# A change to a kernel

A Trainium2 kernel in raw Bass for eight cores. Each change is traced through the code before it is run; then its result is given, and at the end why.

## The inputs

From the reference program:

~~~python
D_MODEL = 1024
BATCH = 8
SEQ = 2048
DEPTH = 1
MLA_HEADS = 8
Q_LORA_RANK = 384
KV_LORA_RANK = 128
QK_NOPE_DIM = 64
QK_ROPE_DIM = 32
V_HEAD_DIM = 64
QK_HEAD_DIM = QK_NOPE_DIM + QK_ROPE_DIM
MLA_WIDTH = MLA_HEADS * V_HEAD_DIM
Q_BLOCK = 128
ROPE_THETA = 10000.0
SGU_GROUPS = 8
SGU_GROUP_DIM = 64
SGU_WIDTH = SGU_GROUPS * SGU_GROUP_DIM
CHUNK = 128
RMS_EPS = 1e-6
LN_EPS = 1e-5
DN_ALPHA = (2.0 * DEPTH) ** 0.25
DN_BETA = (8.0 * DEPTH) ** -0.25
IN_SPLITS = (Q_LORA_RANK, KV_LORA_RANK, QK_ROPE_DIM, MLA_WIDTH,
             SGU_WIDTH, SGU_WIDTH, SGU_WIDTH, D_MODEL, D_MODEL)
IN_WIDTH = sum(IN_SPLITS)
def setup_inputs(seed: int = 0) -> dict:
    key = jax.random.key(seed)
    ks = jax.random.split(key, 17)
    nrm = jax.random.normal
    f32 = jnp.float32
    x = nrm(ks[0], (BATCH, SEQ, D_MODEL), f32)
    offset = jax.random.randint(ks[1], (BATCH, 1), 0, 4096, dtype=jnp.int32)
    positions = (offset + jnp.arange(SEQ, dtype=jnp.int32)[None, :]).astype(jnp.int32)
    w_in = nrm(ks[2], (DEPTH, D_MODEL, IN_WIDTH), f32) * D_MODEL ** -0.5
    b_in = 0.02 * nrm(ks[3], (DEPTH, IN_WIDTH), f32)
    g_q = 1.0 + 0.02 * nrm(ks[4], (DEPTH, Q_LORA_RANK), f32)
    w_uq = nrm(ks[5], (DEPTH, Q_LORA_RANK, MLA_HEADS, QK_HEAD_DIM), f32) * Q_LORA_RANK ** -0.5
    g_kv = 1.0 + 0.02 * nrm(ks[6], (DEPTH, KV_LORA_RANK), f32)
    w_ukv = nrm(ks[7], (DEPTH, KV_LORA_RANK, MLA_HEADS, QK_NOPE_DIM + V_HEAD_DIM), f32) * KV_LORA_RANK ** -0.5
    w_oa = nrm(ks[8], (DEPTH, MLA_WIDTH, D_MODEL), f32) * (MLA_WIDTH ** -0.5 * DN_BETA)
    sgu_ln_g = 1.0 + 0.02 * nrm(ks[9], (DEPTH, SGU_WIDTH), f32)
    sgu_ln_b = 0.02 * nrm(ks[10], (DEPTH, SGU_WIDTH), f32)
    w_s = nrm(ks[11], (DEPTH, SGU_GROUPS, CHUNK, CHUNK), f32) * CHUNK ** -0.5
    b_s = 1.0 + 0.02 * nrm(ks[12], (DEPTH, SGU_GROUPS, CHUNK), f32)
    w_ob = nrm(ks[13], (DEPTH, SGU_WIDTH, D_MODEL), f32) * (SGU_WIDTH ** -0.5 * DN_BETA)
    w_out = nrm(ks[14], (DEPTH, D_MODEL, D_MODEL), f32) * (D_MODEL ** -0.5 * DN_BETA)
    ln_g = 1.0 + 0.02 * nrm(ks[15], (DEPTH, D_MODEL), f32)
    ln_b = 0.02 * nrm(ks[16], (DEPTH, D_MODEL), f32)
    return {"x": x, "positions": positions, "w_in": w_in, "b_in": b_in,
            "g_q": g_q, "w_uq": w_uq, "g_kv": g_kv, "w_ukv": w_ukv, "w_oa": w_oa,
            "sgu_ln_g": sgu_ln_g, "sgu_ln_b": sgu_ln_b, "w_s": w_s, "b_s": b_s,
            "w_ob": w_ob, "w_out": w_out, "ln_g": ln_g, "ln_b": ln_b}
~~~

## The kernel

This version passes the check below. Parts that the changes do not touch are left out, as marked.

~~~python
import math
import numpy as np
import concourse.bass as bass
import concourse.mybir as mybir
from concourse.bass_utils import run_bass_kernel_spmd
from contextlib import ExitStack
F32 = mybir.dt.float32
BF16 = mybir.dt.bfloat16
I32 = mybir.dt.int32
AF = mybir.ActivationFunctionType
ALU = mybir.AluOpType
X = mybir.AxisListType.X
S_ = 2048
D_ = 1024
NT = 4
TC = 512
ALPHA = 2.0 ** 0.25
QSCALE = 96.0 ** -0.5
RMS_EPS = 1e-6
LN_EPS = 1e-5
PI = math.pi
C1 = 6.28125
# ... lines 23 to 31 stand in the diff
    def __init__(self, e):
        self.e = e
        self.at = {}
    def wait_ge(self, sem, value):
# ... lines 36 to 78 stand in the diff
    return plan
def build():
    nc = bass.Bass("TRN2", target_bir_lowering=False)
    def din(name, shape, dt=F32):
        return nc.dram_tensor(name, shape, dt, kind="ExternalInput").ap()
# ... lines 84 to 99 left out
    with ExitStack() as st:
        def sb(name, shape, dt):
            return st.enter_context(nc.sbuf_tensor(name, shape, dt))
        def sem(name):
            return st.enter_context(nc.semaphore(name))
# ... lines 105 to 111 stand in the diff
        wbf = sb("wbf", [128, NRING * 1024], BF16)
# ... lines 113 to 120 stand in the diff
        col = sb("col", [128, 304], F32)
# ... lines 122 to 129 stand in the diff
        qTf = qT[:, :, :].rearrange("p a b -> p (a b)")
        tmpf = tmp[:, :].bitcast(F32)
        early = [wst[0][:, :], wst[1][:, :]] + [t_[:, 4 * k:4 * k + 4, 1536:2048].bitcast(F32)
                                                for t_ in (kT, qT) for k in range(2)]
# ... lines 134 to 140 stand in the diff
        wkv = YB[:, 4608:5632]
        wq = YB[:, 5632:7936].rearrange("p (c n) -> p c n", c=3)
# ... lines 143 to 145 left out
        cqn = [tmp[:, i * 1536:(i + 1) * 1536].rearrange("p (c n) -> p c n", c=3) for i in range(2)]
        ckvn = [tmp[:, 3072 + i * 512:3584 + i * 512] for i in range(2)]
        ang = [tmpf[:, 2048 + i * 512:2560 + i * 512] for i in range(3)]
# ... lines 149 to 158 stand in the diff
        rp = [Rw[:, k, :] for k in range(4)]
        vn = ZA[:, 0:4096].bitcast(BF16).rearrange("k (t f) -> k t f", t=16)
        vt = [ZA[:, 4096 + i * 512:4608 + i * 512] for i in range(4)]
        za = ZA[:, :].rearrange("p (c n) -> p c n", c=4)
        tabK = wbf[64:128, 0:4096].bitcast(F32)
# ... lines 164 to 170 stand in the diff
        TA = [Vp[:, i * 2048:i * 2048 + 1024].bitcast(F32) for i in range(3)]
        TB = [Vp[:, i * 2048 + 1024:i * 2048 + 2048].bitcast(F32) for i in range(3)]
        lnG, lnB = Vp[:, 6144:8192].bitcast(F32), Vp[:, 8192:10240].bitcast(F32)
# ... lines 174 to 177 left out
        def ts(tc):
            return slice(tc * TC, (tc + 1) * TC)
        def ya(p, c):
            at = p * 2048 + c * 512
            return ZA[:, at:at + 256].bitcast(BF16)
# ... lines 183 to 209 stand in the diff
        def piece(src, n, dst, inner):
            pieces.append((src, n, dst, inner))
            return len(pieces)
# ... lines 213 to 225 left out
        NE = len(pieces)
        for k in range(4):
            v_in = piece(w_v[k], 1024, wV[:, 2 * k:2 * k + 2, :], 512)
        g_in = [0] * 36
        def group(i):
# ... lines 231 to 240 left out
        def stage(i):
            return i % NEARLY if i < NE else (i - NE) % 2
        def uses(i):
            return sum(1 for k in range(i + 1) if stage(k) == stage(i))
# ... lines 245 to 260 stand in the diff
                w.wait_ge(p_u if i % 2 else p_zb, 4 * (i // 2) + 4)
            elif i < 12:
                w.wait_ge(p_za, 4 * (i - 8) + 4)
# ... lines 264 to 273 stand in the diff
        def sync(e):
            w = Waits(e)
            def load(i):
                src, n, dst, inner = pieces[i]
                w.wait_ge(g_cast, before(i) + 1)
                if stage(i) >= 2:
                    e.dma_start(out=early[stage(i)][:, 0:n // 256, :],
                                in_=src.rearrange("p (a b) -> p a b", b=256)).then_inc(d_st[stage(i)], 16)
                else:
                    e.dma_start(out=early[stage(i)][:, 0:n], in_=src).then_inc(d_st[stage(i)], 16)
# ... lines 284 to 304 left out
            w.wait_ge(p_ex, 32)
            e.dma_start(out=bvb, in_=b_v.partition_broadcast(128)).then_inc(d_bv, 16)
# ... lines 307 to 315 stand in the diff
                e.dma_start(out=xrow[t % 4], in_=x[t * 128:(t + 1) * 128, :]).then_inc(d_x[t % 4], 16)
            for t in range(4):
# ... lines 318 to 329 left out
        def pool(e):
# ... lines 331 to 347 left out
            def cast_group(i):
                if i >= NRING:
                    group_done(w, i - NRING)
                cast(g_in[i] - 1)
            e.memset(onesb[:], 1.0).then_inc(g_const, 1)
            e.memset(onesf[:], 1.0).then_inc(g_const, 1)
            e.memset(nhalf[:], -0.5).then_inc(g_const, 1)
            e.memset(epsq[:], RMS_EPS).then_inc(g_const, 1)
            for i in range(kv_in + 4):
# ... lines 357 to 364 stand in the diff
                w.wait_ge(v_kpe, 2 * tc + 2)
                e.tensor_tensor(out=kpeb[:, ts(tc)], in0=kt1, in1=kt2, op=ALU.add).then_inc(g_kpe, 1)
            def query_rope(tc):
                w.wait_ge(d_rot, 32 * tc)
                w.wait_ge(v_qx, 4 * tc + 3)
                e.tensor_tensor(out=xr[0], in0=rp[0], in1=rp[1], op=ALU.subtract).then_inc(g_rot, 1)
                w.wait_ge(v_qx, 4 * tc + 4)
# ... lines 372 to 396 left out
            for t in range(16):
# ... lines 398 to 406 left out
                e.tensor_tensor(out=rs, in0=rs, in1=nhalf[:, 0:1], op=ALU.pow).then_inc(g_rs, 1)
            for p in range(4):
                for tc in range(NT):
                    n = 4 * p + tc
                    w.wait_ge(a_zb, n + 1)
                    w.wait_ge(a_u, n + 1)
                    e.tensor_tensor(out=ub[n % 2], in0=ub[n % 2], in1=zb[tc], op=ALU.mult).then_inc(g_uz, 1)
# ... lines 414 to 442 stand in the diff
                for r_ in range(2):
                    if 17 + 3 * m + r_ < 36:
                        cast_group(17 + 3 * m + r_)
# ... lines 446 to 465 left out
        def tensor(e):
# ... lines 467 to 601 left out
            for p in range(4):
                w.wait_ge(g_cast, g_in[8 + p])
                for tc in range(NT):
                    n = 4 * p + tc
                    w.wait_ge(a_za, n - 3)
                    project(ring(8 + p), tc, ps[:, n % 4, :]).then_inc(p_za, 1)
            w.wait_ge(v_mix, 16)
# ... lines 609 to 661 stand in the diff
                for tc in range(NT):
                    it = 4 * m + tc
                    b = 4 * (it % 2)
                    w.wait_ge(g_cast, g_in[12 + 3 * m])
                    w.wait_ge(a_m, 2 * (it - 2) + 1)
                    project(ring(12 + 3 * m), tc, ps[:, b, :]).then_inc(p_ga, 1)
                    w.wait_ge(g_cast, g_in[13 + 3 * m])
                    w.wait_ge(a_m, 2 * (it - 2) + 2)
# ... lines 670 to 676 stand in the diff
                    w.wait_ge(v_yb, 16)
                    w.wait_ge(v_m, 2 * (it - 2) + 2)
                    for p in range(4):
                        i = e.matmul(ps[:, b + 3, :], lhsT=wab[:, 4 + p, :], rhs=ybT[:, p, ts(tc)], start=p == 0, stop=p == 3)
                    i.then_inc(p_ab, 1)
            w.wait_ge(g_cast, o_in[7])
            w.wait_ge(a_m, 64)
            w.wait_ge(v_m, 64)
            for t in range(16):
# ... lines 686 to 692 left out
                i.then_inc(p_o, 1)
        def scalar(e):
            w = Waits(e)
# ... lines 696 to 702 stand in the diff
            def spread_out(k):
                w.wait_ge(p_tab, k + 1)
                dst = (cosT, sinT, tabK)[k // 4][:, ts(k % 4)]
                first = 64 if k >= 8 else 0
                e.activation(out=dst, in_=ps[first:128, 4 + k % 4, :], func=AF.Copy, scale=1.0).then_inc(a_tab, 1)
            for tc in range(NT):
                for g in range(4):
# ... lines 710 to 713 left out
                    e.activation(out=Rw[:, g, :], in_=ps[:, g, :], func=AF.Identity, bias=bm[:, g:g + 1],
                                 scale=1.0).then_inc(a_lat, 1)
                    w.wait_ge(p_sq, 4 * (tc - 1) + g + 1)
                    e.activation(out=SQ[:, g, :], in_=ps[:, g, :], func=AF.Square, bias=bm[:, g:g + 1],
                                 scale=1.0).then_inc(a_lat, 1)
# ... lines 719 to 721 left out
                for k in range(2):
                    w.wait_ge(p_sq, 4 * tc + 3 + k)
                    e.activation(out=SQ[:, k, :], in_=ps[:, 4 + k, :], func=AF.Ln, bias=epsq[:, 0:1],
                                 scale=(1.0 / 384, 1.0 / 128)[k]).then_inc(a_r, 1)
# ... lines 726 to 728 left out
                def query_out(qc):
                    w.wait_ge(g_cast, NE if qc == 3 else 0)
                    for i, row in ((2, 0), (3, 0), (4, 0), (4, 1), (5, 0), (5, 1)):
                        w.wait_ge(p_q, 6 * qc + i + 1)
                        e.activation(out=qT[0:64, 2 * (i - 2) + row, ts(qc)],
                                     in_=ps[64 * row:64 * row + 64, QBANK[i], :], func=AF.Copy, scale=1.0).then_inc(a_qn, 1)
                if tc >= 1:
                    query_out(tc - 1)
                w.wait_ge(g_cast, NE if tc == 3 else 0)
# ... lines 738 to 750 stand in the diff
                    t = s_
                    w.wait_ge(v_v1, t + 1)
# ... lines 753 to 758 left out
            for p in range(4):
                for tc in range(NT):
# ... lines 761 to 763 left out
                    e.activation(out=zb[tc], in_=ps[:, n % 3, :], func=AF.Silu, bias=bm[:, 12 + p:13 + p],
                                 scale=1.0).then_inc(a_zb, 1)
                for tc in range(NT):
# ... lines 767 to 769 left out
                    e.activation(out=ub[n % 2], in_=ps[:, 3 + n % 3, :], func=AF.Gelu_apprx_tanh, bias=bm[:, 8 + p:9 + p],
                                 scale=1.0).then_inc(a_u, 1)
            for p in range(4):
                for tc in range(NT):
                    n = 4 * p + tc
                    w.wait_ge(p_za, n + 1)
# ... lines 776 to 803 stand in the diff
                w.wait_ge(g_add, it - 2)
                w.wait_ge(p_ga, it + 1)
                e.activation(out=TA[it % 3], in_=ps[:, b, :], func=AF.Tanh, bias=bmh[:, 16 + m:17 + m],
                             scale=0.5).then_inc(a_m, 1)
                w.wait_ge(p_gb, it + 1)
                e.activation(out=TB[it % 3], in_=ps[:, b + 1, :], func=AF.Tanh, bias=bmh[:, 24 + m:25 + m],
                             scale=0.5).then_inc(a_m, 1)
            for t in range(17):
# ... lines 812 to 817 left out
                if t >= 1:
# ... lines 819 to 821 left out
                    w.wait_ge(a_sq, t)
                    e.activation(out=rr[(t - 1) % NR], in_=rr[(t - 1) % NR], func=AF.Identity, bias=nmr,
                                 scale=rf).then_inc(a_o, 1)
        def vector(e):
            w = Waits(e)
            n = 0
# ... lines 828 to 840 stand in the diff
                    n = step(e.tensor_scalar(out=A0, in0=A0, scalar1=PI / 2, scalar2=None, op0=ALU.add))
                w.wait_ge(v_rope, n)
                n = step(e.tensor_scalar(out=K0, in0=A0, scalar1=1.0 / (2 * PI), scalar2=ROUND, op0=ALU.mult, op1=ALU.add))
                w.wait_ge(v_rope, n)
                n = step(e.tensor_scalar(out=K0, in0=K0, scalar1=ROUND, scalar2=None, op0=ALU.subtract))
                w.wait_ge(v_rope, n)
# ... lines 847 to 850 left out
                w.wait_ge(v_rope, n)
                n = step(e.tensor_scalar(out=K0, in0=ang[1 + k], scalar1=1.0 / (2 * PI), scalar2=ROUND, op0=ALU.mult,
                                         op1=ALU.add))
                w.wait_ge(v_rope, n)
                n = step(e.tensor_scalar(out=K0, in0=K0, scalar1=ROUND, scalar2=None, op0=ALU.subtract))
# ... lines 856 to 862 stand in the diff
                first = 64 if k >= 8 else 0
                e.tensor_copy(out=dst, in_=ps[first:128, 4 + k % 4, :]).then_inc(v_tab, 1)
            def query_rope(tc):
                w.wait_ge(v_cn, 4 * min(tc + 1, 3) + 4)
# ... lines 867 to 877 left out
            for tc in range(NT):
# ... lines 879 to 881 left out
                e.scalar_tensor_tensor(out=ckvn[tc % 2], in0=Rw[:, 3, :], scalar=gkv, in1=SQ[:, 1, :],
                                       op0=ALU.mult, op1=ALU.mult).then_inc(v_cn, 1)
# ... lines 884 to 890 stand in the diff
                w.wait_ge(v_tab, 6)
                w.wait_ge(g_kpe, tc)
                e.scalar_tensor_tensor(out=kt1, in0=ps[0:32, 6, :], scalar=bk[0:32, :], in1=tabK[0:32, ts(tc)],
# ... lines 894 to 913 stand in the diff
            for g in range(8):
                p = g // 2
                rows = slice((g % 2) * 64, (g % 2) * 64 + 64)
                e.scalar_tensor_tensor(out=bias2[rows, p, :], in0=ps[rows, g // 4, (g % 4) * 128:(g % 4 + 1) * 128],
                                       scalar=sg_b[rows, p:p + 1], in1=bias2[rows, p, :], op0=ALU.mult,
                                       op1=ALU.add).then_inc(v_b2, 1)
# ... lines 920 to 946 left out
            for p in range(4):
                for tc in range(NT):
                    n = 4 * p + tc
                    w.wait_ge(p_mix, n + 1)
                    w.wait_ge(v_yb, n)
                    e.scalar_tensor_tensor(out=mt.rearrange("f (k t) -> f k t", k=4),
                                           in0=ps[:, 6 + tc % 2, :].rearrange("f (k t) -> f k t", k=4), scalar=sg_g[:, p:p + 1],
                                           in1=bias2[:, p:p + 1, :].broadcast_to([128, 4, 128]), op0=ALU.mult,
                                           op1=ALU.add).then_inc(v_mix, 1)
# ... lines 956 to 982 stand in the diff
                w.wait_ge(a_m, 2 * it + 2)
                e.scalar_tensor_tensor(out=TA[it % 3], in0=TA[it % 3], scalar=1.0, in1=ps[:, b + 2, :], op0=ALU.add,
                                       op1=ALU.mult).then_inc(v_m, 1)
                e.scalar_tensor_tensor(out=TB[it % 3], in0=TB[it % 3], scalar=1.0, in1=ps[:, b + 3, :], op0=ALU.add,
                                       op1=ALU.mult).then_inc(v_m, 1)
# ... lines 988 to 1029 left out
def _prep(x, positions, w_in, b_in, g_q, w_uq, g_kv, w_ukv, w_oa, sgu_ln_g, sgu_ln_b, w_s, b_s,
# ... lines 1031 to 1034 left out
    cols = np.r_[0:512, 544:1568, 2080:4640]
# ... lines 1036 to 1045 left out
        for at in (12, 8):
# ... lines 1047 to 1115 left out
~~~

## The check

Each version is built for the chip and then run in the instruction-level simulator with its race detector on. The run must end, and the outputs must be finite and agree with the reference within bounds. A version can fail by a data race, a semaphore race, a deadlock, NaN or inf, wrong values, a read of memory that it has not written, or a refusal by the build. The simulator fills memory that was never written with NaN and refuses most reads of bytes that still belong to an earlier tile.

## Change 1, to the kernel above

~~~diff
--- before.py
+++ after.py
@@ -23,9 +23,9 @@
 C2 = 2.0 * math.pi - 6.28125
 ROUND = 1.5 * 2.0 ** 23
 NEG = -1.0e30
-LAG = 3
-AHEAD = 2
-NP = 5
+LAGP = (5, 4, 3, 3)
+NBANK = 6
+NTR = 12
 NEARLY = 6
 NRING = 5
 class Waits:
@@ -36,43 +36,25 @@
         if value > self.at.get(sem.name, 0):
             self.at[sem.name] = value
             self.e.wait_ge(sem, value)
-UNITS = [(c, h) for c in range(NT) for h in range(8)]
-def unit_groups(c):
-    return [(i, s, 512) for s in range(c) for i in range(2)] + [(0, c, 256), (1, c, 512)]
+ITEMS = [(c, p, t, hh) for c in (3, 2, 1, 0) for p in range(4) for t in range(4 * c, 4 * c + 4) for hh in range(2)]
+def widths(c, t):
+    return [512] * c + [128 * (t % 4 + 1)]
 def attention_plan():
     plan = []
-    count = {"slot": 0, "group": 0}
     pending = []
-    def sweep(u, k):
-        plan.append(("max", u, k, count["group"]))
-        count["group"] += 1
-    def row(u):
-        plan.append(("row", u, count["group"]))
-        count["group"] += 1
+    seg = 0
     def values():
-        u, j, slot = pending.pop(0)
-        plan.append(("pv", u, j, slot))
-        if j == 4 * UNITS[u][0] + 3:
-            plan.append(("norm", u))
-    for u in range(AHEAD):
-        for k in range(len(unit_groups(UNITS[u][0]))):
-            sweep(u, k)
-    row(0)
-    for u, (c, h) in enumerate(UNITS):
-        n = 4 * c + 4
-        ahead = u + AHEAD
-        todo = len(unit_groups(UNITS[ahead][0])) if ahead < len(UNITS) else 0
-        done = 0
-        for j in range(n):
-            plan.append(("s", u, j, count["slot"]))
-            pending.append((u, j, count["slot"]))
-            count["slot"] += 1
-            if j == n // 2 and u + 1 < len(UNITS):
-                row(u + 1)
-            while done < todo * (j + 1) // n:
-                sweep(ahead, done)
-                done += 1
-            if len(pending) > LAG:
+        q = pending.pop(0)
+        plan.append(("pv", q))
+        if q % 2 == 1:
+            plan.append(("norm", q // 2))
+    for i, (c, p, t, hh) in enumerate(ITEMS):
+        for s in range(c + 1):
+            plan.append(("s", i, s, seg))
+            seg += 1
+        if hh == 1:
+            pending.append(i // 2)
+            while len(pending) > LAGP[c]:
                 values()
     while pending:
         values()
@@ -105,7 +87,7 @@
         xTb = sb("xTb", [128, 8, S_], BF16)
         kT = sb("kT", [128, 8, S_], BF16)
         qT = sb("qT", [128, 8, S_], BF16)
-        Vp = sb("Vp", [128, 16 * 768], BF16)
+        Vp = sb("Vp", [128, 12288], BF16)
         ZA = sb("ZA", [128, 8192], F32)
         YB = sb("YB", [128, 4 * S_], BF16)
         wst = [sb("wst%d" % i, [128, 1024], F32) for i in range(2)]
@@ -113,8 +95,7 @@
         tmp = sb("tmp", [128, 7168], BF16)
         identb = sb("identb", [128, 128], BF16)
         onesb = sb("onesb", [128, 128], BF16)
-        maskK = sb("maskK", [128, 128], BF16)
-        maskQ = sb("maskQ", [128, 256], BF16)
+        maskQ = sb("maskQ", [128, 128], BF16)
         onesf = sb("onesf", [128, 128], F32)
         wsb = sb("wsb", [128, 1024], BF16)
         bias2 = sb("bias2", [128, 4, 128], F32)
@@ -122,8 +103,9 @@
         bmh = sb("bmh", [128, 32], F32)
         epsq = sb("epsq", [128, 1], F32)
         nhalf = sb("nhalf", [128, 1], F32)
-        mx = [sb("mx%d" % i, [128, 4, 4], F32) for i in range(3)]
-        nm = [sb("nm%d" % i, [128, 4], F32) for i in range(3)]
+        gqs = sb("gqs", [128, 3], F32)
+        mx = [sb("mx%d" % i, [128, 4], F32) for i in range(4)]
+        nm = [sb("nm%d" % i, [128, 1], F32) for i in range(4)]
         small = sb("small", [128, 48], F32)
         ps = st.enter_context(nc.psum_tensor("ps", [128, 8, 512], F32))
         kTf = kT[:, :, :].rearrange("p a b -> p (a b)")
@@ -134,7 +116,7 @@
         bm, bk, gq, gkv = col[:, 0:32], col[0:64, 32:33], col[:, 33:36], col[:, 36:37]
         sg_g, sg_b, invf = col[:, 37:41], col[:, 41:45], col[:, 45:46]
         spread, spreadC, spreadS = col[:, 48:176], col[:, 176:240], col[:, 240:304]
-        cst = Vp[:, 6144:6144 + 4352].bitcast(F32)
+        cst = Vp[:, 7936:7936 + 4352].bitcast(F32)
         tri01, bsb = cst[:, 512:640], cst[:, 640:1152].rearrange("p (a b) -> p a b", a=4)
         wL = YB[:, 0:4096].rearrange("p (g c n) -> p g c n", g=4, c=8)
         wkpe = YB[:, 4096:4608].rearrange("p (c n) -> p c n", c=8)
@@ -149,10 +131,7 @@
         zb = [tmpf[:, i * 512:(i + 1) * 512] for i in range(4)]
         ub = [tmpf[:, (4 + i) * 512:(5 + i) * 512] for i in range(2)]
         mt = tmpf[:, 3072:3584]
-        PT = [tmp[:, i * 512:(i + 1) * 512] for i in range(NP)]
-        diag = tmp[:, NP * 512:(NP + 1) * 512].rearrange("p (a b) -> p a b", a=4)
-        O2 = [tmp[:, (NP + 1 + 2 * i) * 512:(NP + 3 + 2 * i) * 512].bitcast(F32) for i in range(2)]
-        L2 = [tmp[:, (NP + 5 + 2 * i) * 512:(NP + 7 + 2 * i) * 512].bitcast(F32) for i in range(2)]
+        L2 = [tmp[:, 6144 + i * 512:6656 + i * 512].bitcast(F32) for i in range(2)]
         cosT, sinT = ZA[:, 0:2048], ZA[:, 2048:4096]
         Rw = ZA[:, 4096:6144].rearrange("p (j n) -> p j n", j=4)
         SQ = ZA[:, 6144:8192].rearrange("p (j n) -> p j n", j=4)
@@ -164,7 +143,7 @@
         kt1, kt2 = wbf[0:32, 0:1024].bitcast(F32), wbf[0:32, 1024:2048].bitcast(F32)
         kpeb = wbf[0:32, 2048:4096]
         xr = [wbf[:, 4096 + k * 512:4608 + k * 512] for k in range(2)]
-        V4 = Vp[:, :].rearrange("k (t c) -> k t c", t=16)
+        V4 = Vp[:, 0:8192].rearrange("k (t c) -> k t c", t=16)
         mg = kT
         wOut = qTf[:, 0:8192].rearrange("p (c n) -> p c n", c=8)
         xrow = [qTf[:, 8192 + i * 2048:8192 + (i + 1) * 2048].bitcast(F32) for i in range(4)]
@@ -183,27 +162,28 @@
         def ring(i):
             k = i % NRING
             return wbf[:, k * 1024:(k + 1) * 1024].rearrange("p (c n) -> p c n", c=8)
-        d_pos, d_col, d_cst, d_bv, d_one, d_kpe, d_rot, d_ln = (sem(n) for n in (
-            "d_pos", "d_col", "d_cst", "d_bv", "d_one", "d_kpe", "d_rot", "d_ln"))
+        d_pos, d_col, d_cst, d_bv, d_kpe, d_rot, d_ln = (sem(n) for n in (
+            "d_pos", "d_col", "d_cst", "d_bv", "d_kpe", "d_rot", "d_ln"))
         d_st = [sem("d_st%d" % i) for i in range(NEARLY)]
         d_x = [sem("d_x%d" % i) for i in range(4)]
         d_out = [sem("d_out%d" % i) for i in range(NR)]
+        d_tr = [sem("d_tr%d" % i) for i in range(NTR)]
         g_kpe = sem("g_kpe")
-        g_cast, g_const, g_rot, g_rs, g_vn, g_uz, g_dg, g_ya, g_add, g_ln, g_rf, g_o = (sem(n) for n in (
-            "g_cast", "g_const", "g_rot", "g_rs", "g_vn", "g_uz", "g_dg", "g_ya", "g_add", "g_ln", "g_rf", "g_o"))
+        g_cast, g_const, g_rot, g_rs, g_vn, g_uz, g_ya, g_add, g_ln, g_rf, g_o = (sem(n) for n in (
+            "g_cast", "g_const", "g_rot", "g_rs", "g_vn", "g_uz", "g_ya", "g_add", "g_ln", "g_rf", "g_o"))
         p_tab, a_tab, v_tab = sem("p_tab"), sem("a_tab"), sem("v_tab")
         a_nv = sem("a_nv")
         v_nv = sem("v_nv")
         p_lat, p_sq, p_kpe, p_ex, p_q, p_b2, p_v, p_zb, p_u, p_mix, p_za = (sem(n) for n in (
             "p_lat", "p_sq", "p_kpe", "p_ex", "p_q", "p_b2", "p_v", "p_zb", "p_u", "p_mix", "p_za"))
-        p_max, p_row, p_s, p_pv, p_ga, p_gb, p_ab, p_o = (sem(n) for n in (
-            "p_max", "p_row", "p_s", "p_pv", "p_ga", "p_gb", "p_ab", "p_o"))
+        p_s, p_pv, p_ga, p_gb, p_ab, p_o = (sem(n) for n in (
+            "p_s", "p_pv", "p_ga", "p_gb", "p_ab", "p_o"))
         a_sin, a_lat, a_r, a_k, a_vv, a_qn, a_v, a_zb, a_u, a_za = (sem(n) for n in (
             "a_sin", "a_lat", "a_r", "a_k", "a_vv", "a_qn", "a_v", "a_zb", "a_u", "a_za"))
-        a_row, a_exp, a_ln, a_rd, a_m, a_sq, a_o = (sem(n) for n in (
-            "a_row", "a_exp", "a_ln", "a_rd", "a_m", "a_sq", "a_o"))
-        v_rope, v_one, v_cn, v_kpe, v_k, v_vv, v_qn, v_qx, v_b2 = (sem(n) for n in (
-            "v_rope", "v_one", "v_cn", "v_kpe", "v_k", "v_vv", "v_qn", "v_qx", "v_b2"))
+        a_exp, a_ln, a_rd, a_m, a_sq, a_o = (sem(n) for n in (
+            "a_exp", "a_ln", "a_rd", "a_m", "a_sq", "a_o"))
+        v_rope, v_cn, v_kpe, v_k, v_vv, v_qn, v_qx, v_b2 = (sem(n) for n in (
+            "v_rope", "v_cn", "v_kpe", "v_k", "v_vv", "v_qn", "v_qx", "v_b2"))
         v_v1, v_st, v_ag, v_mix, v_yb, v_max, v_nm, v_o, v_m, v_r, v_mean, v_nmr, v_g = (sem(n) for n in (
             "v_v1", "v_st", "v_ag", "v_mix", "v_yb", "v_max", "v_nm", "v_o", "v_m", "v_r", "v_mean", "v_nmr", "v_g"))
         pieces = []
@@ -245,16 +225,50 @@
         def before(i):
             return max([k for k in range(i) if stage(k) == stage(i)], default=-1)
         plan = attention_plan()
-        NSLOT = sum(1 for s_ in plan if s_[0] == "s")
-        last_slot = {s_[1]: s_[3] for s_ in plan if s_[0] == "s"}
-        max_n = {s_[1:3]: i for i, s_ in enumerate([y for y in plan if y[0] == "max"])}
-        freed = {}
+        NSEG = sum(1 for s_ in plan if s_[0] == "s")
+        NPAIR = len(ITEMS) // 2
+        SHORT = min(i for i, it in enumerate(ITEMS) if it[0] == 0)
+        last_seg = {s_[1]: s_[3] for s_ in plan if s_[0] == "s"}
+        max_n = {s_[3]: i for i, s_ in enumerate([y for y in plan if y[0] == "s" and ITEMS[y[1]][0] > 0])}
+        plan_pair = {}
         for s_ in plan:
-            if s_[0] == "max":
-                freed[s_[3]] = (v_max, max_n[s_[1:3]] + 1)
-            elif s_[0] == "row":
-                freed[s_[2]] = (a_row, s_[1] + 1)
-        NGROUP = len(freed)
+            if s_[0] == "s":
+                newest = s_[1] // 2
+            elif s_[0] == "norm":
+                plan_pair[s_] = newest
+        UNIT = [tmp[:, k * 512:] for k in range(12)] + [wbf[:, k * 512:] for k in range(10)]
+        UNIT += [Vp[:, 8192 + k * 512:] for k in range(8)]
+        UNIT += [wst[k // 4][:, (k % 4) * 256:].bitcast(BF16) for k in range(8)]
+        PLACES = [(0, 12), (12, 22), (22, 30), (30, 34), (34, 38)]
+        P_COUNT = (8, 7, 4, 3)
+        def buffers(c):
+            n = c + 1
+            found = []
+            for lo, hi in PLACES:
+                if c > 0 or (lo, hi) in ((0, 12), (22, 30)):
+                    found += [(k, UNIT[k][:, 0:n * 512]) for k in range(lo, hi - n + 1, n)]
+            return found
+        before_, after_, held_before, held_after = [], [], [], []
+        owner = {}
+        for i, it in enumerate(ITEMS):
+            found = buffers(it[0])
+            k = i - min(j for j, o in enumerate(ITEMS) if o[0] == it[0])
+            np_ = P_COUNT[it[0]]
+            nt_ = min(len(found) - np_, NTR)
+            for kind, (first, view), views, held in (
+                    ("P", found[k % np_], before_, held_before),
+                    ("T", found[np_ + k % nt_], after_, held_after)):
+                units = range(first, first + it[0] + 1)
+                held.append(sorted({owner[u] for u in units if u in owner}))
+                for u in units:
+                    owner[u] = (kind, i)
+                views.append(view)
+        def wait_held(w, held):
+            for kind, k in held:
+                if kind == "P":
+                    w.wait_ge(d_tr[k % NTR], 16 * (k // NTR + 1))
+                else:
+                    w.wait_ge(p_pv, k // 2 + 1)
         QBANK = (0, 1, 2, 3, 7, 2)
         def group_done(w, i):
             if i < 8:
@@ -264,10 +278,9 @@
             else:
                 m, r_ = divmod(i - 12, 3)
                 w.wait_ge((p_ga, p_gb, p_ab)[r_], 4 * m + 4)
-        def heads(u):
-            c, h = UNITS[u]
-            p, hh = divmod(h, 2)
-            return c, h, p, slice(64 * hh, 64 * hh + 64), slice(64 - 64 * hh, 128 - 64 * hh)
+        def half_unit(u):
+            c, p, t, hh = ITEMS[4 * u]
+            return c, p, slice(256 * (u % 2), 256 * (u % 2) + 256), slice(t * 128, t * 128 + 256)
         vstat = [(small[:, i * 6:i * 6 + 6], small[:, 24 + i * 2:26 + i * 2], small[:, 32 + i:33 + i],
                   small[:, 36 + i:37 + i]) for i in range(4)]
         rstat = [[small[:, i * 5 + k:i * 5 + k + 1] for k in range(5)] for i in range(NR)]
@@ -307,9 +320,29 @@
             for i in range(NE + 2, NE + 4):
                 load(i)
             scatter_q(3)
-            for i in range(NE + 4, len(pieces)):
+            first_m = g_in[12] - 1
+            for i in range(NE + 4, first_m):
                 load(i)
-            w.wait_ge(p_pv, NSLOT)
+            w.wait_ge(g_cast, first_m)
+            w.wait_ge(p_za, 16)
+            w.wait_ge(g_uz, 16)
+            w.wait_ge(v_yb, 16)
+            n_piece = first_m
+            for i, (ic, ip, it_, hh) in enumerate(ITEMS):
+                if i >= NTR:
+                    w.wait_ge(p_pv, (i - NTR) // 2 + 1)
+                wait_held(w, held_after[i])
+                w.wait_ge(a_exp, last_seg[i] + 1)
+                width = 128 * (it_ + 1)
+                e.dma_start(out=after_[i][:, 0:width].rearrange("k (b q) -> k b q", q=128), in_=before_[i][:, 0:width],
+                            transpose=True).then_inc(d_tr[i % NTR], 16)
+                if i >= SHORT + 12 and i % 4 == 3:
+                    w.wait_ge(p_pv, SHORT // 2)
+                    load(n_piece)
+                    n_piece += 1
+            for i in range(n_piece, len(pieces)):
+                load(i)
+            w.wait_ge(p_pv, NPAIR)
             e.dma_start(out=lnG, in_=ln_g.partition_broadcast(128)).then_inc(d_ln, 16)
             e.dma_start(out=lnB, in_=ln_b.partition_broadcast(128)).then_inc(d_ln, 16)
             def load_rows(t):
@@ -357,8 +390,7 @@
                 cast(i)
             w.wait_ge(d_cst, 16)
             e.tensor_copy(out=identb[:], in_=cst[:, 0:128]).then_inc(g_const, 1)
-            e.tensor_copy(out=maskK[:], in_=cst[:, 128:256]).then_inc(g_const, 1)
-            e.tensor_copy(out=maskQ[:], in_=cst[:, 256:512]).then_inc(g_const, 1)
+            e.tensor_copy(out=maskQ[:], in_=cst[:, 256:384]).then_inc(g_const, 1)
             for i in range(kv_in + 4, kv_in + 7):
                 cast(i)
             def key_rope(tc):
@@ -414,29 +446,24 @@
                     if tc == 0:
                         cast_group(2 * p + 5)
                 cast_group(2 * p + 6)
-            for i in range(13, 12 + NRING):
+            n_group = 12
+            for s_ in plan:
+                if s_[0] == "norm":
+                    u = s_[1]
+                    ic, p, cols, toks = half_unit(u)
+                    w.wait_ge(a_rd, u + 1)
+                    e.tensor_tensor(out=L2[u % 2], in0=L2[u % 2], in1=za[:, p, toks], op=ALU.mult).then_inc(g_ya, 1)
+                    if 4 * u >= SHORT + 8 and n_group < 12 + NRING:
+                        w.wait_ge(p_pv, SHORT // 2)
+                        cast_group(n_group)
+                        n_group += 1
+            for i in range(n_group, 12 + NRING):
                 cast_group(i)
-            for s_ in plan:
-                if s_[0] == "max" and s_[2] == len(unit_groups(UNITS[s_[1]][0])) - 1:
-                    u = s_[1]
-                    w.wait_ge(v_nm, u + 1)
-                    w.wait_ge(p_row, u)
-                    e.tensor_tensor(out=diag, in0=identb[:, :].unsqueeze(1).broadcast_to([128, 4, 128]),
-                                    in1=nm[u % 3][:, :].unsqueeze(2).broadcast_to([128, 4, 128]),
-                                    op=ALU.mult).then_inc(g_dg, 1)
-                elif s_[0] == "norm" and s_[1] % 2 == 1:
-                    pp = s_[1] // 2
-                    c, h, p, orow, drow = heads(s_[1])
-                    w.wait_ge(a_rd, pp + 1)
-                    e.tensor_tensor(out=L2[pp % 2], in0=L2[pp % 2], in1=za[:, p, ts(c)], op=ALU.mult).then_inc(g_ya, 1)
-                    w.wait_ge(v_o, 2 * pp + 2)
-                    w.wait_ge(g_ya, 2 * pp + 1)
-                    e.tensor_tensor(out=ya(p, c), in0=O2[pp % 2], in1=L2[pp % 2], op=ALU.mult).then_inc(g_ya, 1)
             def add(it):
                 m, tc = divmod(it, NT)
                 w.wait_ge(v_m, 2 * it + 2)
                 e.tensor_tensor(out=mg[:, m, ts(tc)], in0=TA[it % 3], in1=TB[it % 3], op=ALU.add).then_inc(g_add, 1)
-            w.wait_ge(p_s, NSLOT)
+            w.wait_ge(p_s, NSEG)
             for m in range(8):
                 for tc in range(3):
                     add(4 * m + tc)
@@ -609,53 +636,37 @@
             w.wait_ge(a_za, 16)
             w.wait_ge(d_kpe, 64)
             w.wait_ge(d_rot, 128)
-            w.wait_ge(d_one, 16)
-            w.wait_ge(v_one, 2)
             for s_ in plan:
-                u = s_[1]
-                c, h, p, orow, drow = heads(u)
-                if s_[0] == "max":
-                    i, seg, wide = unit_groups(c)[s_[2]]
-                    b = 4 + 2 * (s_[3] % 2)
-                    if s_[3] >= 2:
-                        w.wait_ge(freed[s_[3] - 2][0], freed[s_[3] - 2][1])
+                if s_[0] == "s":
+                    i, s, g = s_[1:]
+                    ic, p, t, hh = ITEMS[i]
+                    h = 2 * p + hh
+                    wide = widths(ic, t)[s]
+                    w.wait_ge(a_exp, g - NBANK + 1)
+                    j = e.matmul(ps[:, g % NBANK, 0:wide], lhsT=qT[0:96, h, t * 128:(t + 1) * 128],
+                                 rhs=kT[0:96, h, s * 512:s * 512 + wide], start=True, stop=s < ic)
+                    if s == ic:
+                        j = e.matmul(ps[:, g % NBANK, wide - 128:wide], lhsT=identb[:, :], rhs=maskQ[:, :], start=False,
+                                     stop=True)
+                    j.then_inc(p_s, 1)
+                elif s_[0] == "pv":
+                    q = s_[1]
+                    ic, p, t, hh = ITEMS[2 * q]
+                    u = q // 2
+                    at = 256 * (u % 2) + 128 * (q % 2)
+                    w.wait_ge(a_ln, u - 1)
+                    w.wait_ge(v_o, u - 1)
                     for k in range(2):
-                        t = 4 * c + 2 * i + k
-                        j = e.matmul(ps[:, b + k, 0:wide], lhsT=qT[0:96, h, t * 128:(t + 1) * 128],
-                                     rhs=kT[0:96, h, seg * 512:seg * 512 + wide], start=True, stop=seg < c)
-                        if seg == c:
-                            at = 256 * i + 128 * k
-                            mw = 256 - 128 * k
-                            j = e.matmul(ps[:, b + k, at:at + mw], lhsT=identb[:, :], rhs=maskQ[:, 0:mw], start=False,
-                                         stop=True)
-                    j.then_inc(p_max, 1)
-                elif s_[0] == "row":
-                    b = 4 + 2 * (s_[2] % 2)
-                    w.wait_ge(freed[s_[2] - 2][0], freed[s_[2] - 2][1])
-                    w.wait_ge(g_dg, u + 1)
-                    e.matmul(ps[:, b, :], lhsT=onesb[:, :], rhs=diag, start=True, stop=True).then_inc(p_row, 1)
-                elif s_[0] == "s":
-                    j, slot = s_[2], s_[3]
-                    c0 = max(0, j - 4 * c) * 128
-                    w.wait_ge(a_row, u + 1)
-                    w.wait_ge(a_exp, slot - 1)
-                    i = e.matmul(ps[:, slot % 2, c0:512], lhsT=kT[0:97, h, j * 128:(j + 1) * 128],
-                                 rhs=qT[0:97, h, c * 512 + c0:(c + 1) * 512], start=True, stop=j < 4 * c)
-                    if j >= 4 * c:
-                        i = e.matmul(ps[:, slot % 2, c0:c0 + 128], lhsT=identb[:, :], rhs=maskK[:, :], start=False, stop=True)
-                    i.then_inc(p_s, 1)
-                elif s_[0] == "pv":
-                    j, slot = s_[2], s_[3]
-                    c0 = max(0, j - 4 * c) * 128
-                    v0 = p * 192 + (h % 2) * 64
-                    if j == 0:
-                        w.wait_ge(v_o, u - 1)
-                        w.wait_ge(a_ln, u - 1)
-                    w.wait_ge(a_exp, slot + 1)
-                    e.matmul(ps[:, 2 + u % 2, c0:512], lhsT=V4[:, j, v0:v0 + 128], rhs=PT[slot % NP][:, c0:512], start=j == 0,
-                             stop=j == 4 * c + 3).then_inc(p_pv, 1)
-            w.wait_ge(v_max, len(max_n))
-            w.wait_ge(a_row, 32)
+                        w.wait_ge(d_tr[(2 * q + k) % NTR], 16 * ((2 * q + k) // NTR + 1))
+                    for j in range(t + 1):
+                        for k in range(2):
+                            e.matmul(ps[64 * k:64 * k + 64, 6, at:at + 128], lhsT=V4[:, j, (2 * p + k) * 64:(2 * p + k) * 64 + 64],
+                                     rhs=after_[2 * q + k][:, j * 128:(j + 1) * 128], start=j == 0, stop=j == t)
+                        for k in range(2):
+                            i = e.matmul(ps[64 * k:64 * k + 64, 7, at:at + 128], lhsT=onesb[:, 0:64],
+                                         rhs=after_[2 * q + k][:, j * 128:(j + 1) * 128], start=j == 0, stop=j == t)
+                    i.then_inc(p_pv, 1)
+            w.wait_ge(a_exp, NSEG)
             w.wait_ge(v_o, 32)
             w.wait_ge(a_ln, 32)
             for m in range(8):
@@ -670,7 +681,6 @@
                     project(ring(13 + 3 * m), tc, ps[:, b + 1, :]).then_inc(p_gb, 1)
                     wab = ring(14 + 3 * m)
                     w.wait_ge(g_cast, g_in[14 + 3 * m])
-                    w.wait_ge(g_ya, 8 * tc + 8)
                     w.wait_ge(v_m, 2 * (it - 2) + 1)
                     for p in range(4):
                         e.matmul(ps[:, b + 2, :], lhsT=wab[:, p, :], rhs=ya(p, tc), start=p == 0, stop=p == 3)
@@ -696,7 +706,7 @@
             e.dma_start(out=ang[2].bitcast(I32), in_=pos).then_inc(d_pos, 16)
             e.dma_start(out=col[:], in_=columns).then_inc(d_col, 16)
             for k in range(2):
-                w.wait_ge(v_rope, (9, 17)[k])
+                w.wait_ge(v_rope, (10, 18)[k])
                 e.activation(out=ang[1 + k], in_=ang[1 + k], func=AF.Sin, scale=0.999999).then_inc(a_sin, 1)
             w.wait_ge(d_col, 16)
             w.wait_ge(g_const, 4)
@@ -738,13 +748,10 @@
                 for i in range(4):
                     w.wait_ge(p_ex, 8 * tc + i + 1)
                     e.activation(out=kT[0:64, 2 * i, ts(tc)], in_=ps[0:64, 4 + i, :], func=AF.Copy, scale=1.0).then_inc(a_k, 1)
-                w.wait_ge(g_const, 9 if tc >= 2 else 0)
+                w.wait_ge(g_const, 8 if tc == 3 else 0)
                 for i in (0, 2):
                     w.wait_ge(p_ex, 8 * tc + 5 + i)
-                    e.activation(out=V4[:, 4 * tc + i, :].rearrange("k (p c d) -> k p c d", p=4, c=3)[:, :, 0:3:2, :],
-                                 in_=ps[:, 4 + i, :].rearrange("k (p e d) -> k p e d", p=4, e=2),
-                                 func=AF.Copy, scale=1.0).then_inc(a_vv, 1)
-            e.dma_start(out=kT[96:97, :, :].rearrange("o a b -> o (a b)"), in_=onesb[:, :]).then_inc(d_one, 16)
+                    e.activation(out=V4[:, 4 * tc + i, :], in_=ps[:, 4 + i, :], func=AF.Copy, scale=1.0).then_inc(a_vv, 1)
             query_out(3)
             for s_ in range(19):
                 if s_ < 16:
@@ -776,28 +783,30 @@
                     e.activation(out=za[:, p, ts(tc)], in_=ps[:, n % 4, :], func=AF.Silu, bias=bm[:, 4 + p:5 + p],
                                  scale=1.0).then_inc(a_za, 1)
             w.wait_ge(v_yb, 16)
+            w.wait_ge(g_uz, 16)
+            w.wait_ge(p_za, 16)
+            to_invert = []
             for s_ in plan:
-                u = s_[1]
-                c, h, p, orow, drow = heads(u)
-                if s_[0] == "row":
-                    b = 4 + 2 * (s_[2] % 2)
-                    w.wait_ge(p_row, u + 1)
-                    e.activation(out=qT[96:97, h, ts(c)], in_=ps[96:97, b, :], func=AF.Copy, scale=1.0).then_inc(a_row, 1)
-                elif s_[0] == "s":
-                    j, slot = s_[2], s_[3]
-                    c0 = max(0, j - 4 * c) * 128
-                    w.wait_ge(p_s, slot + 1)
-                    w.wait_ge(p_pv, slot - NP + 1)
-                    e.activation(out=PT[slot % NP][:, c0:512], in_=ps[:, slot % 2, c0:512], func=AF.Exp,
-                                 scale=QSCALE).then_inc(a_exp, 1)
+                if s_[0] == "s":
+                    i, s, g = s_[1:]
+                    ic, p, t, hh = ITEMS[i]
+                    wide = widths(ic, t)[s]
+                    if s == 0:
+                        wait_held(w, held_before[i])
+                        w.wait_ge(v_nm, i + 1)
+                    e.activation(out=before_[i][:, s * 512:s * 512 + wide], in_=ps[:, g % NBANK, 0:wide], func=AF.Exp,
+                                 bias=nm[i % 4][:, 0:1], scale=1.0).then_inc(a_exp, 1)
                 elif s_[0] == "norm":
-                    pp = u // 2
-                    w.wait_ge(p_pv, last_slot[u] + 1)
-                    w.wait_ge(g_ya, 2 * (pp - 1))
-                    e.activation(out=L2[pp % 2][orow, :], in_=ps[drow, 2 + u % 2, :], func=AF.Ln).then_inc(a_ln, 1)
-                    if u % 2 == 1:
-                        w.wait_ge(a_ln, u + 1)
-                        e.activation(out=L2[pp % 2], in_=L2[pp % 2], func=AF.Exp, scale=-1.0).then_inc(a_rd, 1)
+                    u = s_[1]
+                    ic, p, cols, toks = half_unit(u)
+                    w.wait_ge(p_pv, 2 * u + 2)
+                    w.wait_ge(v_o, u - 1)
+                    e.activation(out=L2[u % 2], in_=ps[:, 7, cols], func=AF.Ln).then_inc(a_ln, 1)
+                    to_invert.append(u)
+                if to_invert and (s_[0] == "s" and s_[2] == 0 or s_[0] == "norm" and u >= 29):
+                    u = to_invert.pop()
+                    w.wait_ge(a_ln, u + 1)
+                    e.activation(out=L2[u % 2], in_=L2[u % 2], func=AF.Exp, scale=-1.0).then_inc(a_rd, 1)
             for it in range(32):
                 m, tc = divmod(it, NT)
                 b = 4 * (it % 2)
@@ -828,13 +837,13 @@
             def step(ins):
                 ins.then_inc(v_rope, 1)
                 return n + 1
-            ones = Vp[:, :].rearrange("k (g c) -> k g c", c=192)[:, :, 64:128]
             A0, K0 = ang[0], tmpf[:, 0:512]
             w.wait_ge(d_pos, 16)
             n = step(e.tensor_copy(out=A0, in_=ang[2].bitcast(I32)))
             w.wait_ge(d_col, 16)
             w.wait_ge(v_rope, n)
             n = step(e.tensor_scalar(out=A0, in0=A0, scalar1=invf, scalar2=None, op0=ALU.mult))
+            n = step(e.tensor_scalar(out=gqs[:], in0=gq, scalar1=QSCALE, scalar2=None, op0=ALU.mult))
             for k in range(2):
                 if k:
                     w.wait_ge(v_rope, n)
@@ -856,7 +865,6 @@
                 w.wait_ge(v_rope, n)
                 n = step(e.scalar_tensor_tensor(out=ang[1 + k], in0=K0, scalar=-2.0 * PI, in1=ang[1 + k], op0=ALU.mult,
                                                 op1=ALU.add))
-            e.memset(ones[:, 0:32, :], 1.0).then_inc(v_one, 1)
             for k in range(1, 12, 2):
                 w.wait_ge(p_tab, k + 1)
                 dst = (cosT, sinT, tabK)[k // 4][:, ts(k % 4)]
@@ -884,7 +892,7 @@
                 w.wait_ge(a_r, 4 * tc + 4)
                 w.wait_ge(p_q, 6 * (tc - 1))
                 for j in range(3):
-                    e.scalar_tensor_tensor(out=cqn[tc % 2][:, j, :], in0=Rw[:, j, :], scalar=gq[:, j:j + 1], in1=SQ[:, 0, :],
+                    e.scalar_tensor_tensor(out=cqn[tc % 2][:, j, :], in0=Rw[:, j, :], scalar=gqs[:, j:j + 1], in1=SQ[:, 0, :],
                                            op0=ALU.mult, op1=ALU.mult).then_inc(v_cn, 1)
                 w.wait_ge(p_kpe, tc + 1)
                 w.wait_ge(a_tab, 6)
@@ -894,20 +902,16 @@
                                        op0=ALU.add, op1=ALU.mult).then_inc(v_kpe, 1)
                 e.scalar_tensor_tensor(out=kt2, in0=ps[32:64, 6, :], scalar=bk[32:64, :], in1=tabK[32:64, ts(tc)],
                                        op0=ALU.add, op1=ALU.mult).then_inc(v_kpe, 1)
-                if tc == 2:
-                    w.wait_ge(g_const, 9)
-                    e.memset(ones[:, 32:64, :], 1.0).then_inc(v_one, 1)
                 if tc >= 1:
                     query_rope(tc - 1)
                 w.wait_ge(g_cast, NE if tc == 3 else 0)
                 for i in range(4):
                     w.wait_ge(p_ex, 8 * tc + i + 1)
                     e.tensor_copy(out=kT[0:64, 2 * i + 1, ts(tc)], in_=ps[64:128, 4 + i, :]).then_inc(v_k, 1)
-                w.wait_ge(g_const, 9 if tc >= 2 else 0)
+                w.wait_ge(g_const, 8 if tc == 3 else 0)
                 for i in (1, 3):
                     w.wait_ge(p_ex, 8 * tc + 5 + i)
-                    e.tensor_copy(out=V4[:, 4 * tc + i, :].rearrange("k (p c d) -> k p c d", p=4, c=3)[:, :, 0:3:2, :],
-                                  in_=ps[:, 4 + i, :].rearrange("k (p e d) -> k p e d", p=4, e=2)).then_inc(v_vv, 1)
+                    e.tensor_copy(out=V4[:, 4 * tc + i, :], in_=ps[:, 4 + i, :]).then_inc(v_vv, 1)
             query_rope(3)
             w.wait_ge(p_b2, 2)
             w.wait_ge(g_const, 9)
@@ -956,27 +960,36 @@
                     w.wait_ge(g_uz, n + 1)
                     w.wait_ge(v_mix, n + 1)
                     e.tensor_tensor(out=ybT[:, p, ts(tc)], in0=mt, in1=ub[n % 2], op=ALU.mult).then_inc(v_yb, 1)
+            def out_half(u):
+                ic, p, cols, toks = half_unit(u)
+                w.wait_ge(g_ya, u + 1)
+                e.tensor_tensor(out=ya(p, ic)[:, cols], in0=ps[:, 6, cols], in1=L2[u % 2], op=ALU.mult).then_inc(v_o, 1)
+            to_scale = []
             for s_ in plan:
-                u = s_[1]
-                c, h, p, orow, drow = heads(u)
-                if s_[0] == "max":
-                    gs = unit_groups(c)
-                    i, seg, wide = gs[s_[2]]
-                    b = 4 + 2 * (s_[3] % 2)
-                    w.wait_ge(p_max, max_n[s_[1:3]] + 1)
-                    w.wait_ge(v_nm, u - 2)
-                    e.tensor_reduce(out=mx[u % 3][:, 2 * i:2 * i + 2, seg], in_=ps[:, b:b + 2, 0:wide], axis=X,
-                                    op=ALU.max).then_inc(v_max, 1)
-                    if s_[2] == len(gs) - 1:
-                        w.wait_ge(v_max, max_n[s_[1:3]] + 1)
-                        w.wait_ge(g_dg, u - 2)
-                        e.tensor_reduce(out=nm[u % 3][:, :], in_=mx[u % 3][:, :, 0:c + 1], axis=X, op=ALU.max,
+                if s_[0] == "s":
+                    i, s, g = s_[1:]
+                    ic, p, t, hh = ITEMS[i]
+                    wide = widths(ic, t)[s]
+                    w.wait_ge(p_s, g + 1)
+                    if s == 0 and i >= 4:
+                        w.wait_ge(v_nm, i - 3)
+                        w.wait_ge(a_exp, last_seg[i - 4] + 1)
+                    if ic == 0:
+                        e.tensor_reduce(out=nm[i % 4][:, :], in_=ps[:, g % NBANK, 0:wide], axis=X, op=ALU.max,
                                         negate=True).then_inc(v_nm, 1)
+                    else:
+                        e.tensor_reduce(out=mx[i % 4][:, s:s + 1], in_=ps[:, g % NBANK, 0:wide], axis=X,
+                                        op=ALU.max).then_inc(v_max, 1)
+                        if s == ic:
+                            w.wait_ge(v_max, max_n[g] + 1)
+                            e.tensor_reduce(out=nm[i % 4][:, :], in_=mx[i % 4][:, 0:ic + 1], axis=X, op=ALU.max,
+                                            negate=True).then_inc(v_nm, 1)
+                    if s == ic and hh == 1 and to_scale and to_scale[0][1] <= i // 2:
+                        out_half(to_scale.pop(0)[0])
                 elif s_[0] == "norm":
-                    pp = u // 2
-                    w.wait_ge(p_pv, last_slot[u] + 1)
-                    w.wait_ge(g_ya, 2 * (pp - 1))
-                    e.tensor_copy(out=O2[pp % 2][orow, :], in_=ps[orow, 2 + u % 2, :]).then_inc(v_o, 1)
+                    to_scale.append((s_[1], plan_pair[s_] + 1))
+            for u, n in to_scale:
+                out_half(u)
             for it in range(32):
                 b = 4 * (it % 2)
                 w.wait_ge(p_ab, it + 1)
~~~

### Trace

**Step 1. The diff, hunk by hunk.**
- Constants: LAG, AHEAD and NP go. LAGP, NBANK=6 and NTR=12 arrive.
- Plan: items (c,p,t,hh) of 128 queries, with segments "s", then "pv" per pair and "norm" per half unit.
- Buffers: Vp is flat 12288 and V4 is Vp[0:8192]. maskK goes, maskQ is [128,128], gqs is new, mx/nm have 4 slots, cst moves to Vp[7936:12288], L2 is in tmp[6144:7168].
- Semaphores: d_one, g_dg, p_max, p_row, a_row and v_one go; d_tr[12] arrives.
- Tables: UNIT, PLACES, buffers(), before_, after_, held lists, half_unit.
- sync: loads stop at first_m, then transposes run with late loads among them.
- pool: one const copy fewer; "norm" does one multiply; casting resumes from n_group = 12.
- tensor: scores to banks 0-5, PV to bank 6, sums to bank 7.
- scalar: Sin waits 10/18, V4 copies, exp with bias nm, Ln, inversion.
- vector: gqs, V4 copies, segment maxima, out_half.

**Step 2. Plan counts.** ITEMS has 4·4·4·2 = 128 entries, so 64 pairs and 32 half units. SHORT = 96, the first item of c=0. half_unit(0) reads ITEMS[0] = (3,0,12,0): cols 0:256, toks 1536:1792. half_unit(1) reads ITEMS[4] = (3,0,14,0): cols 256:512. The last, u=31, reads ITEMS[124] = (0,3,2,0): toks 256:512. The indices agree with ya(p, ic).

**Step 3. Buffer spaces.** For c=3, n=4: tmp units 0,4,8; wbf 12,16; Vp 22,26; wst 30,34, making nine. P takes 3 and T takes 6. For c=0: 12+8 = 20, P 8 and T 12. tmp units end at 6144, where L2 starts; wbf units end at 5120; Vp units end at 12288. All fit. Reuse is held by `w.wait_ge(d_tr[k % NTR], ...)` for P and `w.wait_ge(p_pv, k // 2 + 1)` for T.

**Step 4. Operand rules for the transpose.** It is issued from sync, 2-byte, 128 partitions, SBUF destination, at offsets in multiples of 512 bf16. The Trainium skill requires HWDGE, 2-byte data, a partition count in multiples of 16 and 32-byte alignment; these hold. Only sync transposes, so the two-stream corruption does not arise.

**Step 5. Rope counts.** The gqs step adds one v_rope increment before the k loop, so the Sin waits go from 9/17 to 10/18. `w.wait_ge(v_rope, n)` after it uses the new n. gqs then feeds cqn in place of gq. QSCALE moves into q, so exp runs with scale=1.0 and nm as bias. The values are consistent.

**Step 6. Is g_const still able to reach every wait?** One increment, maskK's copy, is gone, and the V4 waits drop from 9 to 8. The vector line after `query_rope(3)` still has `w.wait_ge(g_const, 9)`. The printed increments are four memsets, identb and maskQ, six in all; any further ones are in left-out lines. If the old total was 9, this wait hangs; if it was 10 or more, it is met. The deciding lines are left out, so this stays open.

**Step 7. Pool's casts around the attention.** Printed loop, p = 0..3: `if tc == 0: cast_group(2 * p + 5)`, and after the tc loop `cast_group(2 * p + 6)`.
- p=0: groups 5, 6.
- p=1: groups 7, 8.
- p=3: groups 11, 12.

Group 12 is therefore cast inside this loop, which is why the earlier code went on with `range(13, 12 + NRING)`. The new code goes on with `n_group = 12`, so group 12 would be cast twice. The more pressing question is whether its piece has been loaded at the first cast.

**Step 8. When is group 12's piece loaded?** cast_group(12) is `cast(g_in[12] - 1)`, and `first_m = g_in[12] - 1` is that same piece. sync now runs `for i in range(NE + 4, first_m): load(i)`, which stops just short of it. Its first load is `load(n_piece)` with n_piece = first_m, under `if i >= SHORT + 12 and i % 4 == 3`, thus at i = 111, after `w.wait_ge(p_pv, SHORT // 2)`, which is p_pv ≥ 48. The body of cast is left out; a copy of a staged piece has to wait for its d_st count to be ordered after the load, and on that reading pool stops here after g_uz reaches 16.

**Step 9. Can attention reach i = 111 with pool stopped?**
- sync passes `g_cast >= first_m` (group 11 is cast at p=3, tc=0), p_za 16, g_uz 16 and v_yb 16, and starts transposing.
- PE does PV for q=0,1 (u=0) and q=2,3 (u=1), with waits v_o ≥ -1 and 0, and p_pv reaches 4.
- For q=4, u=2: `w.wait_ge(v_o, u - 1)` needs v_o ≥ 1.
- v_o comes from out_half(0), which waits `w.wait_ge(g_ya, u + 1)`, so g_ya ≥ 1.
- g_ya comes only from pool's norm multiply, which stands after the p loop in pool's program, behind cast_group(12).
- sync at i=20 needs p_pv ≥ (20-12)//2+1 = 5 and stops.

The cycle is: pool waits on the load of piece first_m; the load waits on sync reaching i=111; sync waits on p_pv; PE waits on v_o; vector waits on g_ya; pool owes g_ya. No other engine increments these on the printed lines. The pool queue is in order, so the multiply cannot pass the cast.

**Step 10. Score banks.** PE rewrites bank g%6 after `a_exp >= g - 5`. Exp of an item waits `v_nm >= i + 1`, which follows all its maxima, so DVE and ACT do not overlap in an item's banks. nm slot reuse waits `a_exp, last_seg[i - 4] + 1`. Closed.

**Step 11. Banks 6 and 7.** PE for unit u+1 waits only a_ln ≥ u and v_o ≥ u, which cover unit u-1. Ln of unit u can therefore read bank 7 while PE writes the other 256 columns of bank 7; the same holds for out_half on bank 6. The Trainium skill says that two engines in one bank and quadrant collide even at disjoint columns. The byte ranges are disjoint, so a detector that works by bytes stays silent; one that works by bank can report it at u=0 against u=1, where nothing orders Ln(0) against PV(1). This is a possible earlier report.

**Step 12. Accumulation bits.** start=True at j=0 clears the bank's bits on the two quadrants of that k. Pairs run one after another, and each half's group is finished before the next start, so no partial sum is lost.

**Step 13. Weighing.** The cycle of steps 7 to 9 holds on every schedule, provided cast waits for its load. Step 6 would also end as a hang. The bank sharing of step 11 is a hazard whose report depends on how banks are tracked. The forecast is a deadlock in early attention, with pool held at the cast of group 12, and a bank-conflict race second.

Verdict before the run: it deadlocks (chance of passing: 4 in 100).

### Result

The version deadlocked.

~~~text
DeadlockException: Deadlock detected!
simulate(): machine quiescent with 5 timeline(s) still parked — deadlock:
  Core 0: DVE waits for PL, PL waits for SP, SP waits for PE, PE waits for ACT, ACT waits for DVE.
  Core 0: DVE is stuck at I-8035 (EventSemaphore, just before kernel.py:966): g_ya (Sem143) is 0 and must be >= 1. PL I-9605 (TensorTensor, kernel.py:455) would add 1, but comes 3 instructions after I-9602, where PL is stuck; 31 more instructions would add to it.
  Core 0: PL is stuck at I-9602 (EventSemaphore, just before kernel.py:372): d_st0 (Sem107) is 208 and must be >= 224. SP I-424 (DMACopy, kernel.py:296) would add 16, but comes 245 instructions after I-179, where SP is stuck; 15 more instructions would add to it.
  Core 0: SP is stuck at I-179 (EventSemaphore, just before kernel.py:337): p_pv (Sem165) is 3 and must be >= 4. PE I-2114 (Matmult, kernel.py:666) would add 1, but comes 70 instructions after I-2044, where PE is stuck; 60 more instructions would add to it.
  Core 0: PE is stuck at I-2044 (EventSemaphore, just before kernel.py:646): a_exp (Sem180) is 48 and must be >= 49. ACT I-6528 (Activation, kernel.py:797) would add 1, but comes 1 instruction after I-6527, where ACT is stuck; 271 more instructions would add to it.
  Core 0: ACT is stuck at I-6527 (EventSemaphore, just before kernel.py:797): v_nm (Sem200) is 12 and must be >= 13. DVE I-8048 (TensorReduce, kernel.py:985) would add 1, but comes 13 instructions after I-8035, where DVE is stuck; 115 more instructions would add to it.
~~~

## Trying a fix

Steps 7 to 9 found it. PL waits for d_st0 to go from 208 to 224, the load of piece first_m; SP waits for p_pv 4, at i = 18; DVE waits for g_ya 1. A repair must leave group 12 to the late cast, so p = 3 skips it.

~~~diff
--- before.py
+++ after.py
@@ -446,5 +446,6 @@
                     if tc == 0:
                         cast_group(2 * p + 5)
-                cast_group(2 * p + 6)
+                if p < 3:
+                    cast_group(2 * p + 6)
             n_group = 12
             for s_ in plan:
~~~

Group 11 brings g_cast to first_m, and groups 12 to 16 are then cast once each at units 26 to 30. Their loads at i = 111 to 127 precede the casts that need them, and the later two-stage reuse waits on casts already reachable. The ring and staging buffers are free by p_pv 48. The remaining risk is a fault in the attention that the deadlock hid, above all the bank sharing of step 11. Chance of passing: 86 in 100.

The patched version failed with a data race.

~~~text
PsumBankConflict: PSUM bank conflict (core 0): DVE READ(ps) and the earlier PE WRITE(ps) both use PSUM bank 6, partitions 0-31, and nothing orders them: the earlier instruction is PE instruction #1139 and engine DVE is only synchronized with PE instructions through #1106. Two engines may not access one 2048-byte PSUM bank within the same 32-partition quadrant at the same time, reads included and whether or not their bytes overlap (here partitions 0-63 on PE and 0-127 on DVE): the bank is one single-ported RAM per partition and the hardware does not arbitrate. On trn2 the NEFF runs to completion and NRT reports TRAINIUM_NC_ERROR_TYPE_PSUM_COLLISION (NRT_EXEC_COMPLETED_WITH_ERR, code 1004), a colliding read can return corrupted data and a colliding Activation or DVE write is mostly dropped; measured for every pairing of a PE write, an Activation read or write and a DVE read or write in one block, clean across quadrants and across banks. Order the two with a semaphore wait, or put them on different banks. (neuron-cc's scheduler fences such pairs, in a pass concourse does not run; Tile s
~~~

### A second try, on top of the first

The deadlock is gone and the hazard of step 11 now shows; the first patch was right but uncovered it. The message, cut at its end, names a DVE read and PE write #1139, both on bank 6, with DVE synchronized only through #1106. `out_half(u)` is ordered after p_pv 2 * u + 2, so after unit u. PE enters unit u + 1 with `w.wait_ge(v_o, u - 1)`, which there asks only for v_o >= u, the evacuation of unit u - 1. It writes the other 256 columns of bank 6 while DVE may read. The a_ln wait leaves the same gap between PE and Ln on bank 7. A repair that leaves the columns of banks 6 and 7 as they are must have PE start unit u only after v_o and a_ln reach u. Two stronger waits cure both banks and keep NBANK at 6; another bank pair would take score banks.

~~~diff
--- before.py
+++ after.py
@@ -656,6 +656,6 @@
                     u = q // 2
                     at = 256 * (u % 2) + 128 * (q % 2)
-                    w.wait_ge(a_ln, u - 1)
-                    w.wait_ge(v_o, u - 1)
+                    w.wait_ge(a_ln, u)
+                    w.wait_ge(v_o, u)
                     for k in range(2):
                         w.wait_ge(d_tr[(2 * q + k) % NTR], 16 * ((2 * q + k) // NTR + 1))
~~~

Both readers of the preceding unit now come before PE's next write to banks 6 and 7. The risk is a new cycle. Before the tail, the plan puts norm u - 1 at least a pair before the first pv of unit u, and DVE runs `out_half(u - 1)` after the next pair's maxima, which need scores PE has issued and, through `a_exp`, exps of items four earlier. At the tail, ACT inverts at once, and loads for groups 12 to 16 precede the multiplies required. A later hidden race remains possible. Chance of passing: 87 in 100.

The patched version passed the check.

The pass confirms both patches together; the patched version was not run on a chip. They cure both faults and give up the overlap of PV with the preceding unit's evacuation. `w.wait_ge(v_o, u)` alone suffices, since v_o follows a_rd and a_ln. Giving units of even and odd number separate bank pairs, at the price of two score banks, is another possible repair and was not run. Try 1's "at i = 18" is false: SP parks at i = 12. Try 2's "same gap" on bank 7 holds from c=2 on; c=3's score waits closed it.

## Why change 1 failed

The code and the message give the first rule: a queue parked on a wait cannot run its later increments. Before the change, sync issued the loads of `range(NE + 4, len(pieces))` with no wait on the attention, which protected the cast. A chip would hang too (not run), since the semaphore waits form a cycle. The Trainium skill gives the second: two engines may not share a PSUM bank and quadrant at once, even at disjoint columns. Formerly `2 + u % 2` kept neighbouring units in separate banks.

The trace in hindsight. The forecast was right, and steps 7 to 9 decided it. Step 9 has false details. "p_pv reaches 4": it stops at 3. "sync at i=20" needing 5: it parks at i=12, needing 4 through `wait_held`, since item 12 reuses the T buffer of item 6; i=12 also needs a_exp ≥ 52, so no later i is reached. "PE waits on v_o": it parks on a_exp ≥ 49, through scalar's v_nm ≥ 13.

Step 11: "nothing orders Ln(0) against PV(1)" is false. PV(1), which begins with pair 2, follows segment 47, whose wait a_exp ≥ 42 needs exps issued after Ln(0) on in-order ScalarE. Its bank 6 doubt was real: the run after the first patch reported that bank between DVE and PE, and the patched version orders the two.

Step 8 rested on cast's left-out body; the message confirms the d_st wait. Step 6's g_const doubt is settled: attention ran.

To carry over. When loads are moved behind later work on a queue, list every consumer of each delayed piece, to the last loop trip, and check that none stands ahead of an increment the delayed load itself depends on. When two units come to share a PSUM bank and quadrant by columns, order each unit's first write after the other engines' reads of the unit before it.
